# A change to a kernel

A Trainium2 kernel in Tile. Each change is traced through the code before it is run; then its result is given, and at the end why.

## The inputs

From the reference program:

~~~python
D_MODEL = 1024
BATCH = 1
SEQ = 512
DEPTH = 2
DEC_BATCH = 8
DEC_SEQ = 8
PAST_LEN = 4096
PAGE_SIZE = 128
N_EVEN = (DEPTH + 1) // 2
N_ODD = DEPTH // 2
MIX_HALF = D_MODEL // 2
A_WIDTH = MIX_HALF
CONV_W = 3
B_KDIM = 128
B_VDIM = 128
B_HEADS = MIX_HALF // B_VDIM
C_KDIM = 128
C_VDIM = 128
C_HEADS = MIX_HALF // C_VDIM
D_HDIM = 64
D_HEADS = MIX_HALF // D_HDIM
D_WIDTH = D_HEADS * D_HDIM
D_W_RANK = 64
D_A_RANK = 64
D_G_RANK = 128
D_FF = ((8 * D_MODEL // 3 + 127) // 128) * 128
N_MEM = 256
X_HEADS = 4
X_HDIM = D_MODEL // X_HEADS
CHUNK = 64
NORM_EPS = 1e-6
RWKV_GN_EPS = 64e-5
ROPE_BASE = 10000.0
EVEN_SIZES = (A_WIDTH, A_WIDTH, A_WIDTH, B_HEADS * B_KDIM, B_HEADS * B_KDIM, B_HEADS * B_VDIM, B_HEADS * B_VDIM)
C_SIZES = (C_HEADS * C_KDIM, C_HEADS * C_KDIM, C_HEADS * C_VDIM, C_HEADS * C_VDIM)
D_SIZES = (D_WIDTH, D_WIDTH, D_WIDTH, D_W_RANK, D_A_RANK, D_G_RANK)
EVEN_IN = sum(EVEN_SIZES)
C_IN = sum(C_SIZES)
D_IN = sum(D_SIZES)
ODD_IN = C_IN + D_IN
~~~

The reference program's inputs, by name, type and shape:

~~~text
x_prompt: float32 [1, 512, 1024]
x_sample: float32 [8, 8, 1024]
state_conv: float32 [1, 8, 2, 512]
state_hgrn: float32 [1, 8, 4, 128, 128]
state_ret: float32 [1, 8, 4, 128, 128]
state_rwkv: float32 [1, 8, 8, 64, 64]
state_shift: float32 [1, 8, 1792]
cache_mem_k: float32 [2, 8, 256, 4, 256]
cache_mem_v: float32 [2, 8, 256, 4, 256]
mem_prompt: float32 [1, 256, 1024]
ffn1_norm: float32 [2, 1024]
ffn1_w_gu: float32 [2, 1024, 5632]
ffn1_w_down: float32 [2, 2816, 1024]
mix_norm: float32 [2, 1024]
even_w_in: float32 [1, 1024, 3584]
even_w_out: float32 [1, 1024, 1024]
conv_w: float32 [1, 3, 512]
hgrn_lb: float32 [2, 512]
hgrn_gnorm: float32 [1, 512]
odd_w_in: float32 [1, 1024, 3840]
odd_w_out: float32 [1, 1024, 1024]
ret_gnorm: float32 [1, 512]
rwkv_mu: float32 [1, 1792]
rwkv_w0: float32 [1, 512]
rwkv_w2: float32 [1, 64, 512]
rwkv_a0: float32 [1, 512]
rwkv_a2: float32 [1, 64, 512]
rwkv_g2: float32 [1, 128, 512]
rwkv_k_k: float32 [1, 512]
rwkv_k_a: float32 [1, 512]
rwkv_r_k: float32 [1, 8, 64]
rwkv_lnx_g: float32 [1, 512]
rwkv_lnx_b: float32 [1, 512]
xattn_norm: float32 [2, 1024]
mem_norm: float32 [2, 1024]
xattn_wq: float32 [2, 1024, 1024]
xattn_wkv: float32 [2, 1024, 2048]
xattn_wo: float32 [2, 1024, 1024]
ffn2_norm: float32 [2, 1024]
ffn2_w_gu: float32 [2, 1024, 5632]
ffn2_w_down: float32 [2, 2816, 1024]
final_norm: float32 [1024]
~~~

## The kernel

This version passes the check below. Parts that the changes do not touch are left out, as marked.

~~~python
import math
from contextlib import ExitStack
import ml_dtypes
import numpy as np
import concourse.bass as bass
import concourse.tile as tile
from concourse import mybir
F32 = mybir.dt.float32
F32R = mybir.dt.float32r
U8 = mybir.dt.uint8
BF16 = mybir.dt.bfloat16
AF = mybir.ActivationFunctionType
ALU = mybir.AluOpType
AX = mybir.AxisListType
P = 128
D = 1024
KD = D // P
TP = 512
NB = 8
TS = 8
T = TP + NB * TS
TH = T // 2
FF = 2816
KF = FF // P
# ... lines 25 to 51 left out
def shape_constants():
# ... lines 53 to 62 left out
    for nm, C, n in (('', 128, 128), ('_s', 8, 64)):
# ... lines 64 to 70 left out
        out['kdec' + nm], out['kinv' + nm] = kd, kc
        if not nm:
# ... lines 73 to 81 left out
        same = (k[:, None] // C) == (k[None, :] // C)
# ... lines 83 to 105 left out
    for n, s in enumerate(LEVELS):
        same = (i[:, None] // (2 * s)) == (i[None, :] // (2 * s))
        lv[:, n + 1] = same & ((i[:, None] // s) % 2 == 0) & ((i[None, :] // s) % 2 == 1)
    return out, msk, rope, lv.reshape(P, -1)
def pack(parts, dtype):
    off, w = {}, 0
    for k, v in parts.items():
        off[k] = (w, v.shape[1])
        w += v.shape[1]
    return off, np.ascontiguousarray(np.concatenate([v.astype(dtype) for v in parts.values()], 1))
def constants():
# ... lines 117 to 119 left out
    _, rblob = pack(rope, np.float32)
    return o1, o2, {'c_blob': blob, 'c_mask': mblob, 'c_rope': rblob, 'c_level': level}
COFF, MOFF, CARR = constants()
class Net:
    def __init__(self, ctx, tc, a, o):
        self.tc, self.nc, self.a, self.o = tc, tc.nc, a, o
        sb = lambda n, b: ctx.enter_context(tc.tile_pool(name=n, bufs=b))
        self.cp = sb("const", 1)
        self.wp = sb("weights", 2)
        self.kp = sb("chunks", 1)
        self.sp = sb("small", 4)
        self.dp = ctx.enter_context(tc.tile_pool(name="dram", bufs=1, space=bass.MemoryType.DRAM))
        self.pd = ctx.enter_context(tc.tile_pool(name="pd", bufs=2, space=bass.MemoryType.PSUM))
        self.pm = ctx.enter_context(tc.tile_pool(name="pm", bufs=4, space=bass.MemoryType.PSUM))
        self.bufs = dict(m=7, g0=6, g1=6, t0=3, t1=3)
        self.n = 0
        self.tmp = 't'
        self.lane = 0
    def nm(self, s):
        self.n += 1
        return f"{s}{self.n}"
    def ct(self, tag, dt=F32):
        if tag in ('g', 't'):
            tag += str(self.lane)
        return self.kp.tile([P, T], dt, tag=tag, bufs=self.bufs[tag], name=self.nm(tag))
    def ct2(self, lane, dt=F32):
        return self.kp.tile([P, 2, T], dt, tag=f"x{lane}", bufs=4, name=self.nm("x"))
    def pair(self, dt=F32):
        return self.kp.tile([P, 2, T], dt, tag="y", bufs=6, name=self.nm("y"))
    def two(self, paired, dt=F32R):
        if not paired:
            return self.ct('m', dt), self.ct('m', dt)
        t = self.pair(dt)
        return t[:, 0], t[:, 1]
    def tt(self):
        return self.ct(self.tmp)
    def small(self, w, dt=F32, tag=None, bufs=4):
        if tag == 'S0':
            return self.sp.tile([P, w], dt, tag=tag, bufs=bufs, name=self.nm("S0"))
        return self.sp.tile([P, w], dt, tag=f"{tag or 's'}_{w}_{self.lane}", bufs=bufs, name=self.nm("s"))
    def psd(self):
        return self.pd.tile([P, 2, 512], F32, tag="d", name=self.nm("pd"))
    def psm(self, lane=None):
        lane = self.lane if lane is None else lane
        return self.pm.tile([P, 512], F32, tag=f"m{lane}", bufs=2, name=self.nm("pm"))
    @staticmethod
    def v2(ap):
        return ap.rearrange("p (a n) -> p a n", a=2)
# ... lines 168 to 173 left out
    def setup(self):
        nc, a = self.nc, self.a
        self.cblob = self.cp.tile([P, COFF['qdec'][0]], F32, name="cblob")
        self.mblob = self.cp.tile(list(CARR['c_mask'].shape), BF16, name="mblob")
# ... lines 178 to 188 left out
    def setup_rest(self):
# ... lines 190 to 195 left out
        lv = self.ct('m').bitcast(BF16)[:, :8 * P]
# ... lines 197 to 201 left out
    def run(steps):
        for _ in steps:
            pass
    def raw(self):
        return self.wp.tile([P, 2048], F32, tag="raw", bufs=2, name=self.nm("raw"))
    def load_x(self):
        nc, a = self.nc, self.a
        rows = [a['x_prompt'][0, t:t + P] for t in range(0, TP, P)] + [a['x_sample'].rearrange("b t d -> (b t) d")]
        for i, src in enumerate(rows):
            n = src.shape[0]
            r = self.ct2(i % 2)[:n, :, :512]
            nc.sync.dma_start(r, src.rearrange("p (g d) -> p g d", g=2))
            for g in range(2):
# ... lines 215 to 221 left out
                else:
                    nc.scalar.copy(dst, ps)
    def load_vecs(self, tag, names, queue):
        nc, a = self.nc, self.a
        raw = self.ct('m')[:, :P]
        vec = self.cp.tile([P, 16 if tag == 'n' else P], F32, tag=f"vc{tag}", name=f"vec{tag}")
        r = 0
        for n in names:
            ap = a[n]
            while len(ap.shape) > 1:
                ap = ap.rearrange("a b ... -> (a b) ...")
            ap = ap.rearrange("(r p) -> r p", p=P)
            k = ap.shape[0]
            queue.dma_start(raw[r:r + k], ap)
            self.vo[n] = (vec, r)
            r += k
        ps = self.psm()
        nc.tensor.transpose(ps[:, :r], raw[:r], self.ident[:r, :r])
        nc.scalar.copy(vec[:, :r], ps[:, :r])
# ... lines 241 to 243 left out
    def unit(self, *srcs, ksplit=False):
        nc = self.nc
        nk = srcs[0].shape[0] // P
        cols = sum(s.shape[1] for s in srcs)
        raw = self.raw()[:, :nk * cols].rearrange("p (k f) -> p k f", k=nk)
        c = 0
        for s in srcs:
            nc.sync.dma_start(raw[:, :, c:c + s.shape[1]], s.rearrange("(k p) f -> p k f", p=P))
            c += s.shape[1]
        out = []
        if ksplit:
            for k in range(0, nk, nk // 2):
                h = self.wp.tile([P, nk // 2, cols], F32R, tag="wh", bufs=3, name=self.nm("wh"))
                l = self.wp.tile([P, nk // 2, cols], F32R, tag="wl", bufs=3, name=self.nm("wl"))
                nc.scalar.copy(h, raw[:, k:k + nk // 2])
                nc.vector.tensor_sub(l, raw[:, k:k + nk // 2], h.bitcast(F32))
                out.append((h, l))
            return out
        step = 1024 // nk // P * P
        for c in range(0, cols, step):
            n = nk * step
            h = self.wp.tile([P, 1024], F32R, tag="wh", bufs=3, name=self.nm("wh"))
            l = self.wp.tile([P, 1024], F32R, tag="wl", bufs=3, name=self.nm("wl"))
            h, l = (t[:, :n].rearrange("p (k f) -> p k f", k=nk) for t in (h, l))
            nc.scalar.copy(h, raw[:, :, c:c + step])
            nc.vector.tensor_sub(l, raw[:, :, c:c + step], h.bitcast(F32))
            out += [(h[:, :, m:m + P], l[:, :, m:m + P]) for m in range(0, step, P)]
        return out
    def mm3(self, w, xin):
        nc = self.nc
        wh, wl = w
        ps = self.psd()
        nk = len(xin)
        for k, (xh, xl) in enumerate(xin):
            for w, xs in ((wh, (xh, xl)), (wl, (xh,))):
                for xi, x in enumerate(xs):
                    for hf in range(2):
                        nc.tensor.matmul(
# ... lines 282 to 318 stand in the diff
        for j in range(n):
# ... lines 320 to 349 stand in the diff
            self.xf, self.late = {}, []
            for f in self.TOKENS_EARLY + self.TOKENS_LATE:
                h, l = (self.kp.tile([P, 2 * T], F32R, tag="y", bufs=6, name=self.nm("y")) if f in self.TOKENS_LATE else
                        self.kp.tile([P, 2 * T], F32R, tag=f"x{i}", bufs=4, name=self.nm("x")) for i in range(2))
                self.xf[f] = tuple(t.rearrange("p (j t) -> p j t", j=4) for t in (h, l))
        if c % 2 == 0:
            return
        j = c // 2
# ... lines 358 to 364 stand in the diff
                nc.scalar.copy(h, src)
                nc.vector.tensor_sub(l, src, h.bitcast(F32))
            else:
                nc.scalar.activation(h, src, AF.Identity, scale=g)
                nc.vector.scalar_tensor_tensor(l, src, g, h.bitcast(F32), ALU.mult, ALU.subtract)
# ... lines 370 to 385 stand in the diff
                r()
            self.late = []
    def split(self, x, tag='y'):
        if tag == 'y':
            t = self.pair(F32R)
            h, l = t[:, 0], t[:, 1]
        else:
            h, l = self.ct(tag, F32R), self.ct(tag, F32R)
        self.nc.scalar.copy(h, x)
        self.nc.vector.tensor_sub(l, x, h.bitcast(F32))
        return h, l
    def norm_chunk(self, c, name, base, squares=True, late=False):
        nc = self.nc
        x = self.xT[:, c]
        g = self.vec(name, base + c)
        if c == 0:
            self.xn = []
            self.acc = self.kp.tile([P, T], F32, tag="acc", bufs=1, name=self.nm("acc"))
        if name[:3] == 'ffn':
            self.token_forms(c, name, base, late)
        elif name != 'final_norm':
            t = self.ct2(c % 2, F32R)
            h, l = t[:, 0], t[:, 1]
            nc.scalar.activation(h, x, AF.Identity, scale=g)
            nc.vector.scalar_tensor_tensor(l, x, g, h.bitcast(F32), ALU.mult, ALU.subtract)
            self.xn.append((h, l))
        else:
# ... lines 413 to 416 left out
            self.xn.append(h)
        if squares:
            self.square(c, nc.vector if name == 'final_norm' and c == KD - 1 else nc.gpsimd)
    def square(self, c, eng):
# ... lines 421 to 423 left out
        if c:
            eng.tensor_add(self.acc, self.acc, sq)
    TOK = (0, 128, 256, 384, 448)
    def token_sums(self, sq, rhs):
        g = rhs.shape[1]
        ps = self.psm()
        for i, t0 in enumerate(self.TOK):
            self.nc.tensor.matmul(ps[:, i * g:(i + 1) * g], sq[:, t0:t0 + P], rhs)
        return ps[:, :5 * g]
    def inv_rms(self, sq, rhs, scale, eps):
        ps = self.token_sums(sq, rhs)
        rs = self.small(ps.shape[1])
        self.rsqrt(rs, ps, scale, eps)
        return rs
    def rsqrt(self, rs, x, scale, eps):
        nc = self.nc
        w = x.shape[1]
        ms, st, t = (self.small(w, tag=n, bufs=2) for n in ("ms", "st", "nt"))
        if scale is None:
            nc.vector.tensor_scalar(ms, x, 1e-24, None, ALU.max)
            nc.scalar.activation(st, ms, AF.Sqrt)
        else:
            nc.scalar.activation(st, x, AF.Sqrt, scale=scale, bias=eps)
            nc.vector.tensor_scalar(ms, x, scale, eps, ALU.mult, ALU.add)
        nc.vector.reciprocal(rs, st)
        nc.vector.tensor_mul(t, rs, rs)
        nc.vector.tensor_mul(t, t, ms)
        nc.vector.tensor_scalar(t, t, -0.5, 1.5, ALU.mult, ALU.add)
        nc.vector.tensor_mul(rs, rs, t)
    def inv_rms_all(self, sq, lhsT, scale, eps, out, t):
        nc = self.nc
        ps = [self.psm(), self.psm()]
        half = [slice(0, TH), slice(TH, T)]
        for hf, hs in enumerate(half):
            nc.tensor.matmul(ps[hf][:, :TH], lhsT, sq[:, hs])
            nc.scalar.activation(t[:, hs], ps[hf][:, :TH], AF.Ln, scale=scale, bias=self.eps[:, int(eps != EPS):][:, :1])
        nc.scalar.activation(out, t, AF.Exp, scale=-0.5)
        nc.vector.scalar_tensor_tensor(t, out, -0.5 * scale, out, ALU.mult, ALU.mult)
        for hf, hs in enumerate(half):
            nc.vector.scalar_tensor_tensor(t[:, hs], ps[hf][:, :TH], eps / scale, t[:, hs], ALU.add, ALU.mult)
        nc.vector.scalar_tensor_tensor(out, t, 1.5, out, ALU.add, ALU.mult)
        return out
    def norm_finish(self):
        self.rstd = self.kp.tile([P, T], F32, tag="rstd", bufs=1, name=self.nm("rstd"))
        self.inv_rms_all(self.acc, self.cst('one').to_broadcast([P, P]), 1.0 / D, EPS, self.rstd, self.tt())
    def ffn(self, l, which, nxt, begin=None, then=None):
        nc = self.nc
        gu, dn = self.a[f'ffn{which}_w_gu'][l], self.a[f'ffn{which}_w_down'][l]
# ... lines 472 to 515 stand in the diff
        return t
    def half_tanh(self, ps):
        nc = self.nc
        z, t = self.tt(), self.tt()
        nc.vector.tensor_mul(self.v2(z), ps, self.v2(self.rstd_h))
        nc.scalar.activation(t, z, AF.Tanh)
        return z, t
    def silu_of(self, ps):
        z, t = self.half_tanh(ps)
        out = self.ct('m')
        self.nc.vector.scalar_tensor_tensor(out, t, 1.0, z, ALU.add, ALU.mult)
        return out
    def half_rstd(self):
        self.rstd_h = self.kp.tile([P, T], F32, tag="acc", bufs=1, name=self.nm("rh"))
        self.nc.scalar.mul(self.rstd_h, self.rstd, 0.5)
    def token_major(self, x, tag, scale=None, sample=True):
        nc = self.nc
        ps = self.psm()
        if not isinstance(x, list):
            x = [x[:, c * P:min(T, (c + 1) * P)] for c in range(5)]
        for c in range(4):
            if isinstance(x[c], tuple):
                for r, half in enumerate(x[c]):
                    nc.tensor.matmul(ps[r * 64:(r + 1) * 64, c * P:(c + 1) * P], half, self.ident)
            else:
                nc.tensor.transpose(ps[:, c * P:(c + 1) * P], x[c], self.ident)
        v = self.ct(tag)
        if scale is None:
            nc.scalar.copy(v[:, :TP], ps)
# ... lines 545 to 547 left out
    def token_major_s(self, x, scale=None):
        nc = self.nc
        ps = self.psm()
        nc.tensor.transpose(ps[:64, :P], x, self.ident)
        v = self.small(P, tag="tok", bufs=3)
        if scale is None:
            nc.scalar.copy(v[:64], ps[:64, :P])
# ... lines 555 to 557 left out
    def linear_heads(self, h, att, atts, qh, ktok, kstok, vtok, vstok, dec, dec_s, s_in, s_out, p_out):
        nc = self.nc
        o = self.ct('g')
        S = None
        for c in range(4):
# ... lines 563 to 567 left out
            nc.scalar.copy(o[:, cs], ps[:, :P])
# ... lines 569 to 573 left out
            else:
                nc.vector.scalar_tensor_tensor(Sn, S, dec(c), pu[:, :P], ALU.mult, ALU.add)
# ... lines 576 to 578 left out
        for hf in range(2):
            s0.append(self.small(512, tag="S0", bufs=2).rearrange("p (b v) -> p b v", b=4))
            nc.sync.dma_start(s0[hf], s_in[hf * 4:(hf + 1) * 4].rearrange("b k v -> k b v"))
        ps = self.psm()
        nc.tensor.matmul(ps[:, :64], vstok[:64], atts[:64])
        pi = self.psm()
        for b in range(NB):
            nc.tensor.matmul(pi[:, b * TS:(b + 1) * TS], s0[b // 4][:, b % 4], qh[:, TP + b * TS:TP + (b + 1) * TS])
        nc.scalar.copy(o[:, TP:], ps[:, :64])
        nc.vector.tensor_add(o[:, TP:], o[:, TP:], pi[:, :64])
        shp = [64, 4, P]
        for hf in range(2):
            bs = slice(hf * 4, (hf + 1) * 4)
            vm = self.ct('g')[:64, :512].rearrange("p (b v) -> p b v", b=4)
# ... lines 593 to 596 left out
            if isinstance(dec_s, float):
                nc.gpsimd.tensor_scalar(s0[hf], s0[hf], dec_s, None, ALU.mult)
            else:
                nc.gpsimd.tensor_mul(s0[hf], s0[hf], dec_s[:, bs].unsqueeze(2).to_broadcast([P, 4, P]))
            sv = s0[hf].rearrange("p b v -> p (b v)")
            nc.vector.tensor_add(sv, sv, pu)
            nc.sync.dma_start(s_out[bs].rearrange("b k v -> k b v"), s0[hf])
        return o
    def head_norm(self, o, gn, sg):
        nc = self.nc
        sq = self.ct('g')
        nc.scalar.activation(sq, o, AF.Square)
        rs = self.inv_rms_all(sq, self.cst('one').to_broadcast([P, P]), 1.0 / P, EPS, self.ct('g'), self.tt())
# ... lines 610 to 612 left out
    def gla(self, h, q, f, k, vt):
        nc, a, o_ = self.nc, self.a, self.o
        vtok, vstok = vt
        R, att = self.ct('g'), self.ct('g')
        for li in range(8):
            s = LEVELS[li - 1] if li else 0
            n = T if s <= 4 else TP
            if li:
                w = lambda t: t[:, :n].rearrange("p (b two s) -> p b two s", two=2, s=s)
                Z = self.ct('g')
                zv, qv, kv, fv, rv = w(Z), w(q), w(k), w(f), w(R)
                nc.vector.tensor_mul(zv[:, :, 1], qv[:, :, 1], fv[:, :, 1])
                if s == 1:
                    nc.scalar.copy(zv[:, :, 0], kv[:, :, 0])
                else:
                    nc.vector.tensor_mul(zv[:, :, 0], kv[:, :, 0], rv[:, :, 0])
# ... lines 629 to 646 left out
            if li:
                shp = [P, n // (2 * s), s]
                if s == 1:
                    nc.scalar.activation(rv[:, :, 1], fv[:, :, 0], AF.Copy, scale=0.0, bias=1.0)
                    nc.scalar.copy(rv[:, :, 0], fv[:, :, 1])
# ... lines 652 to 661 left out
    def even_mixer(self, filler, nxt):
        nc, a, o = self.nc, self.a, self.o
        self.tmp = 't'
# ... lines 665 to 670 left out
        mx, e0, e1, c1, c0 = (lb[:, i] for i in range(5))
# ... lines 672 to 675 left out
        nc.vector.tensor_add(c1, e0, e1)
        nc.vector.reciprocal(c1, c1)
        nc.vector.tensor_mul(mx, e0, c1)
        nc.vector.tensor_scalar(c1, mx, -0.5, 0.5, ALU.mult, ALU.add)
        nc.vector.tensor_scalar(c0, mx, 0.5, 0.5, ALU.mult, ALU.add)
        nc1 = e0
        nc.vector.tensor_scalar(nc1, mx, 0.5, -0.5, ALU.mult, ALU.add)
        col = lambda g, h: w_in[:, g * 512 + h * P:g * 512 + (h + 1) * P]
        def proj(h):
            self.lane = h % 2
            uf, uq = self.unit(col(4, h), col(3, h))
            _, t = self.half_tanh(self.mm3(uf, xn))
            fk = self.pair()
            f, k = fk[:, 0], fk[:, 1]
            nc.vector.tensor_scalar(f, t, c1[:, h:h + 1], c0[:, h:h + 1], ALU.mult, ALU.add)
            nc.vector.tensor_scalar(k, t, nc1[:, h:h + 1], c1[:, h:h + 1], ALU.mult, ALU.add)
            q = self.silu_of(self.mm3(uq, xn))
            ui, ug = self.unit(col(5, h), col(6, h))
            vt = self.token_major(self.col_scale(self.mm3(ui, xn)), 'm')
            sg = self.silu_of(self.mm3(ug, xn))
            return q, f, k, vt, sg
        def mix(h, q, f, k, vt, sg):
            self.lane = h % 2
            heads.append(self.head_norm(self.gla(h, q, f, k, vt), self.vec('hgrn_gnorm', h), sg))
# ... lines 700 to 703 left out
        self.lane = 1
# ... lines 705 to 707 left out
        st = self.vec('state_conv', 0, 64).rearrange("p (b t c) -> p b t c", b=NB, t=2)
        for hp in range(2):
            uv, uc, ub = (self.unit(w_in[:, g * 512 + hp * 256:g * 512 + (hp + 1) * 256]) for g in (0, 2, 1))
            for j in range(2):
                ch = 2 * hp + j
                v = self.col_scale(self.mm3(uv[j], xn))
                c = self.col_scale(self.mm3(uc[j], xn))
# ... lines 715 to 718 left out
                nc.gpsimd.tensor_copy(xs[:, :, :2], st[:, :, :, ch])
# ... lines 720 to 727 left out
                for i in (1, 2):
                    nc.vector.scalar_tensor_tensor(cv[:, :TP], ext[:, i:i + TP], w[i], cv[:, :TP], ALU.mult, ALU.add)
                    nc.vector.scalar_tensor_tensor(s8(cv), xs[:, :, i:i + TS], w[i], s8(cv), ALU.mult, ALU.add)
                b = self.col_scale(self.mm3(ub[j], xn))
                y = self.tt()
                nc.vector.tensor_mul(y, b, cv)
                y_a[ch] = self.split(y)
        ps = self.psm()
# ... lines 736 to 741 left out
        self.lane = 0
        self.out_proj(w_out[:512], [y_a[c] for c in range(4)], None)
        p = proj(3)
        self.lane = 0
# ... lines 746 to 748 left out
        self.lane = 0
# ... lines 750 to 754 left out
        for c0 in range(0, D, cols):
# ... lines 756 to 779 left out
        ps = self.psm()
# ... lines 781 to 793 left out
    def shift_mix(self, ps, ci, dst):
# ... lines 795 to 799 left out
        st = self.vec('state_shift', 0, 112).rearrange("p (b c) -> p b c", b=NB)
# ... lines 801 to 803 left out
            dst = self.kp.tile([P, T], F32, tag="rstd", bufs=1, name="sgd")
# ... lines 805 to 810 left out
        for hf in range(2):
# ... lines 812 to 828 left out
        for hs, ps in self.halves(self.cst('bo64'), sq):
# ... lines 830 to 844 left out
        for hs, ps in self.halves(wa[:64], self.la[:64]):
            nc.scalar.activation(lw[:, hs], ps, AF.Tanh, scale=0.5, bias=self.lh[:, j:j + 1])
        nc.vector.tensor_scalar(lw, lw, LOG_DECAY / 2, LOG_DECAY / 2, ALU.mult, ALU.add)
        for hs, ps in self.halves(wa[64:], self.la[64:]):
# ... lines 849 to 863 left out
        for hf in range(2):
# ... lines 865 to 871 left out
        for hs, ps in self.halves(self.cst('bo64'), bonus):
# ... lines 873 to 877 left out
        return dict(ar=ar, ars=ars, tb=a, tk=tk, v=v, bonus=bonus, E=E)
# ... lines 879 to 888 left out
    def by_token(self, x, dst, last=None):
        nc = self.nc
        ps = self.psm()
# ... lines 892 to 906 left out
    def blocks(self, A, X, work):
        nc = self.nc
        B, Y, tmp = work[:72, :256], work[:72, 256:512], work[:72, 512:]
# ... lines 910 to 933 left out
    def inverse(self, A, diag, X, XT, Y):
        nc = self.nc
        c8 = lambda t: t[:, :TP].rearrange("p (c i) -> p c i", i=64)
        full = lambda t: lambda c, q: t[:, c * 64:(c + 1) * 64]
        half = lambda t: lambda c, q: t[q.start // 64][:, c * 64:(c + 1) * 64]
        m4 = self.cst('b16')
        for par, (q, eng) in enumerate(zip(self.Q, (nc.vector, nc.gpsimd))):
# ... lines 941 to 945 left out
        def product(f, g):
            return self.pairs(8, lambda c, q: (f(c, q), g(c, q)), self.psm())
# ... lines 948 to 963 left out
    def delta(self, j, d):
        nc, a_, o_ = self.nc, self.a, self.o
        Q = self.Q
        ar, ars, tb, tk, E = d['ar'], d['ars'], d['tb'], d['tk'], d['E']
        ch = lambda t, c, q: t[q, c * 64:(c + 1) * 64]
        ta = lambda c: ar[c // 4][:, c % 4 * P:c % 4 * P + 64] if c < 8 else ars[:, :64]
# ... lines 970 to 994 left out
        kt, vp, bt, at = S('x3'), [S('x4'), d['v']], S('t1'), S('t2')
        vt = lambda c, q: vp[q.start // 64][:, c * 64:(c + 1) * 64]
        full = lambda t, c: t[:, c * 64:(c + 1) * 64]
# ... lines 998 to 1001 left out
        ps = self.psm()
# ... lines 1003 to 1009 left out
        ps = self.pairs(8, lambda c, q: (full(kt, c), vt(c, q)), self.psm())
# ... lines 1011 to 1014 left out
        XT, Y = [S('x1'), S('x3')], S('x5')
# ... lines 1016 to 1018 left out
        def split_heads(dst, last):
            def put(cs, ps):
                for par, q in enumerate(Q):
                    nc.scalar.copy(last(par)[q] if cs.start else dst[par][q, cs], ps[q])
# ... lines 1023 to 1029 left out
        for c in range(8):
# ... lines 1031 to 1042 left out
            nxt = Z[:, (c + 1) * 64:(c + 2) * 64]
# ... lines 1044 to 1051 left out
        ps = self.psm()
# ... lines 1053 to 1057 left out
        ps = self.psm()
# ... lines 1059 to 1066 left out
        ps = self.pairs(1, lambda _, q: (ut[:, 64:], self.ident[:, q]), self.psm())
        for par, q in enumerate(Q):
            nc.vector.tensor_add(U[par][q, TP:], U[par][q, TP:], ps[q])
        ps = self.psm()
# ... lines 1071 to 1074 left out
        ps = self.psm()
        shp = [64, NB, 64]
        for n, (lhs, src, x) in enumerate(((k8, vp, S('x1')), (bt[:, TP:], U, S('x3')))):
# ... lines 1078 to 1085 left out
        s3 = s0.rearrange("p (b v) -> p b v", b=NB)
        nc.gpsimd.tensor_mul(s3, s3, E[:, 8:].unsqueeze(2).to_broadcast([P, NB, 64]))
        ps = self.psm()
# ... lines 1089 to 1096 left out
    def delta_out(self, j, d):
        nc = self.nc
        o, S = d['o'], self.slots
        g2 = self.small(P, tag="wa", bufs=1)
        nc.sync.dma_start(g2, self.a['rwkv_g2'][0, :, j * P:(j + 1) * P])
        vec = lambda n: self.vec('rwkv_' + n, j)
        for hs, ps in self.halves(self.cst('bo64'), o):
# ... lines 1104 to 1110 left out
        for hs, ps in self.halves(g2, self.sgd):
            nc.vector.tensor_mul(y[:, hs], o[:, hs], ps)
        return y
    def odd_mixer(self, filler, nxt):
        nc, a, o = self.nc, self.a, self.o
        self.tmp = 't'
        self.lane = 0
# ... lines 1118 to 1131 left out
        raw, ds, yd = {}, {}, {}
        self.slot = [{}, {}]
# ... lines 1134 to 1152 left out
        def gate():
            ug, = self.unit(w_in[:, 3712:3840])
            self.sgd = self.shift_mix(self.mm3(ug, xn), 13, None)
            nc.scalar.activation(self.sgd, self.sgd, AF.Tanh, scale=0.5)
            nc.vector.tensor_scalar(self.sgd, self.sgd, 0.5, 0.5, ALU.mult, ALU.add)
            ps = self.psm()
            nc.tensor.transpose(ps[:126, :P], self.sh, self.ident)
            sht = self.small(P, tag="tok", bufs=3)
            nc.scalar.copy(sht[:126], ps[:126, :P])
            nc.sync.dma_start(o['shift_p'][0, 0].rearrange("(c p) -> c p", p=P), sht[:14])
            nc.sync.dma_start(o['shift_s'][0].rearrange("b (c p) -> (b c) p", p=P), sht[14:126])
# ... lines 1164 to 1171 left out
        self.lane = 0
# ... lines 1173 to 1179 left out
        self.lane = 0
# ... lines 1181 to 1196 left out
        self.lane = 0
# ... lines 1198 to 1200 left out
    def mem_stats(self):
        nc = self.nc
        raw = self.raw()
# ... lines 1204 to 1206 left out
        parts = self.small(4)
# ... lines 1208 to 1215 left out
    def wkv(self, l):
        nc, a, o = self.nc, self.a, self.o
        raw = self.raw()
        nc.sync.dma_start(raw.rearrange("p (m d) -> p m d", m=2), a['mem_prompt'][0].rearrange("(m p) d -> p m d", p=P))
        mem = []
        for c in range(0, KD, 4):
            ps = self.psd()
            for k in range(4):
                for m in range(2):
                    nc.tensor.transpose(ps[:, k // 2, (k % 2 * 2 + m) * P:(k % 2 * 2 + m + 1) * P],
                                        raw[:, m * D + (c + k) * P:m * D + (c + k + 1) * P], self.ident)
            for k in range(4):
# ... lines 1228 to 1232 left out
                nc.vector.scalar_tensor_tensor(lo[:, ks], ps[:, k // 2, ks], g, h[:, ks].bitcast(F32), ALU.mult,
                                               ALU.subtract)
                mem.append((h[:, ks], lo[:, ks]))
            yield
        w = a['xattn_wkv'][l]
        for u in range(8):
            parts = self.unit(w[:, u * 256:(u + 1) * 256], ksplit=True)
            st = self.small(512, tag="st", bufs=1)
            ps = self.psd()
            for k in range(KD):
                wh, wl = (t[:, k % 4] for t in parts[k // 4])
                mh, ml = mem[k]
                for m in range(2):
                    ms = slice(m * P, (m + 1) * P)
                    nc.tensor.matmul(ps[:, m, :256], mh[:, ms], wh, start=(k == 0), stop=False)
                    nc.tensor.matmul(ps[:, m, :256], ml[:, ms], wh, start=False, stop=False)
                    nc.tensor.matmul(ps[:, m, :256], mh[:, ms], wl, start=False, stop=(k == KD - 1))
            for m in range(2):
                nc.scalar.activation(st[:, m * 256:(m + 1) * 256], ps[:, m, :256], AF.Identity,
                                     scale=self.mem_rs[:, m:m + 1])
            yield
            dst = o['mem_k_p' if u < 4 else 'mem_v_p'][l, 0, :, u % 4].rearrange("(m p) d -> p m d", p=P)
            nc.sync.dma_start(dst, st.rearrange("p (m d) -> p m d", m=2))
    def load_keys(self, src):
        raw = self.raw().rearrange("p (m d) -> p m d", m=2)
        self.nc.sync.dma_start(raw, src.rearrange("(m p) h d -> p m (h d)", p=P))
        return raw
    def load_values(self, src):
        out = []
        for m in range(2):
            t = self.ct2(m)[:, :, :512]
            self.nc.sync.dma_start(t, src[m * P:(m + 1) * P].rearrange("m (g h) d -> m g (h d)", g=2))
            out.append(t)
        return lambda m, c, n: out[m][:, c // 4, (c % 4) * P:(c % 4) * P + n]
    def keys_T(self, raw, tag, split=False):
        nc = self.nc
        out = []
        for g in range(2):
            kt = self.wp.tile([P, 1024], F32R if split else F32, tag=tag, bufs=3, name=self.nm("kt"))
            ps = self.psd()
            for i in range(4):
                for m in range(2):
                    c = 2 * i + g
                    nc.tensor.transpose(ps[:, i // 2, (i % 2) * MEM + m * P:(i % 2) * MEM + (m + 1) * P],
                                        raw[:, m, c * P:(c + 1) * P], self.ident)
            if split:
                lo = [self.ct('t1', F32R)[:, :512] for _ in range(2)] if g else [
                    t for w in [self.wp.tile([P, 1024], F32R, tag=tag, bufs=3, name=self.nm("kl"))]
# ... lines 1281 to 1283 left out
                out.append((kt, lo))
            else:
                nc.scalar.copy(kt[:, :512], ps[:, 0])
                nc.vector.tensor_copy(kt[:, 512:], ps[:, 1])
                out.append(kt)
        if split:
# ... lines 1290 to 1294 left out
        nc.vector.tensor_reduce(mx, ps, AX.X, ALU.max, negate=True)
        nc.scalar.activation(dst, ps, AF.Exp, bias=mx, accum_out=sm)
        nc.vector.reciprocal(r, sm)
        return r
    def split_to(self, h, l, ps):
        self.nc.scalar.copy(h, ps)
        self.nc.vector.tensor_sub(l, ps, h.bitcast(F32))
    def xattn(self, l, nxt):
        nc, a, o = self.nc, self.a, self.o
        self.tmp = 't'
        self.lane = 0
        self.norm_finish()
        rs = self.ct('t')
        nc.scalar.mul(rs, self.rstd, 1.0 / 16)
        q = []
        qs = self.ct('t')[:, :512].rearrange("p (c t) -> p c t", c=KD)
        for m0 in range(0, KD, 2):
            u = self.unit(a['xattn_wq'][l][:, m0 * P:(m0 + 2) * P])
            for j in range(2):
                t = self.ct('g')
                nc.vector.tensor_mul(self.v2(t), self.mm3(u[j], self.xn), self.v2(rs))
                nc.gpsimd.tensor_copy(qs[:, m0 + j], t[:, TP:])
                q.append([x[:, :TP] for x in self.two(m0 < 6)])
                self.split_to(*q[-1], t[:, :TP])
        kt = self.keys_T(self.load_keys(o['mem_k_p'][l, 0]), "wl", True)
        raw = self.load_keys(o['mem_v_p'][l, 0])
        v = []
        for m in range(2):
            v.append([self.ct2(m, F32R)[:, :, :512] for _ in range(2)])
            self.split_to(*v[m], raw[:, m].rearrange("p (g d) -> p g d", g=2))
        pairs = ((0, 0), (0, 1), (1, 0))
        out = {}
        def prompt_head(h):
            self.lane = 0
            pr = [self.ct('g')[:, :512].rearrange("p (t m) -> p t m", t=2) for _ in range(2)]
# ... lines 1330 to 1338 left out
            for m in range(2):
# ... lines 1340 to 1342 left out
                pT.append([self.ct('g', F32R)[:, :TP], self.ct('t', F32R)[:, :TP]])
                self.split_to(*pT[m], ps)
            for d in range(2):
# ... lines 1346 to 1351 left out
                out[c] = self.two(h > 0) if c != 1 else (self.ct('m', F32R), self.ct('g1', F32R))
                self.split_to(*(t[:, :TP] for t in out[c]), ps)
        so = []
        def sample_group(b):
            self.lane = 1
            g, j = divmod(b, 4)
            ks = self.keys_T(self.load_keys(a['cache_mem_k'][l, b]), "wh")
# ... lines 1359 to 1364 left out
            pr = self.ct('g')
# ... lines 1366 to 1370 left out
            nc.scalar.copy(pr[:, MEM:2 * MEM], ps[:, :MEM])
# ... lines 1372 to 1378 left out
            if j == 0:
                so.append(self.small(512, tag="S0", bufs=2)[:, :MEM])
                nc.vector.tensor_scalar(so[g], ps, r, None, ALU.mult)
            else:
                nc.vector.scalar_tensor_tensor(so[g], ps, r, so[g], ALU.mult, ALU.add)
# ... lines 1384 to 1387 left out
        self.lane = 1
# ... lines 1389 to 1396 left out
        self.lane = 0
        xs = [out[c] for c in range(KD)]
        for m0 in range(0, KD, 2):
            u = self.unit(a['xattn_wo'][l][:, m0 * P:(m0 + 2) * P])
            for j in range(2):
                self.add_x(m0 + j, self.mm3(u[j], xs), 1.0)
                nxt(m0 + j)
    def add_x(self, c, ps, s):
        x = self.v2(self.xT[:, c])
        self.nc.vector.scalar_tensor_tensor(x, ps, s, x, ALU.mult, ALU.add)
    def norm_all(self, name, base):
        for c in range(KD):
            self.norm_chunk(c, name, base, False)
        for c in range(KD):
            self.square(c, self.nc.gpsimd if c % 3 == 1 else self.nc.vector)
    def finish(self):
        nc, o = self.nc, self.o
        self.lane = 0
        rs = self.inv_rms(self.acc, self.cst('one'), 1.0 / D, self.eps[:, 0:1])
        for i, t0 in enumerate((0, 128, 256, 384, 512)):
            n = min(P, T - t0)
            col = rs[:, i:i + 1]
            if i in (2, 3):
                self.lane = 3 - i
                ps = [self.psm(), self.psm()]
            else:
                ps = self.psd()
                ps = [ps[:, 0], ps[:, 1]]
            for c in range(KD):
                nc.tensor.transpose(ps[c // 4][:n, (c % 4) * P:(c % 4 + 1) * P], self.xn[c][:, t0:t0 + n], self.ident)
            y = self.ct2(i % 2)[:, :, :512] if i < 4 else self.raw()[:, :D].rearrange("p (a d) -> p a d", a=2)
            if n == 64:
                half = self.small(1)
                nc.vector.tensor_copy(half[:64], col[64:])
                col = half
            nc.scalar.activation(y[:n, 0], ps[0][:n], AF.Identity, scale=col[:n])
# ... lines 1433 to 1438 stand in the diff
        after = lambda name, l: lambda c: n.norm_chunk(c, name, l * KD)
        n.setup()
        n.ffn(0, 1, after('mix_norm', 0), lambda: n.norm_all('ffn1_norm', 0), n.setup_rest)
        n.even_mixer(lambda: n.wkv(0), after('xattn_norm', 0))
        n.xattn(0, lambda c: n.norm_chunk(c, 'ffn2_norm', 0, late=True))
        n.ffn(0, 2, after('ffn1_norm', 1))
        n.ffn(1, 1, after('mix_norm', 1))
        n.odd_mixer(lambda: n.wkv(1), after('xattn_norm', 1))
        n.xattn(1, lambda c: n.norm_chunk(c, 'ffn2_norm', KD, late=True))
        n.ffn(1, 2, after('final_norm', 0))
        n.finish()
def kernel(**inputs):
    import concourse.bacc as bacc
    from concourse.bass_utils import run_bass_kernel_spmd
    nc = bacc.Bacc("TRN2", target_bir_lowering=False, num_devices=1)
    arrays = {k: np.ascontiguousarray(inputs[k]) for k in IN_SHAPES}
    arrays.update(CARR)
    a = {k: nc.dram_tensor(k, v.shape, mybir.dt.from_np(v.dtype), kind="ExternalInput").ap() for k, v in arrays.items()}
    o = {k: nc.dram_tensor(k, s, F32, kind="ExternalOutput").ap() for k, s in OUT_SHAPES.items()}
    with tile.TileContext(nc) as tc:
        network(tc, a, o)
    r = run_bass_kernel_spmd(nc, [arrays], core_ids=[0]).results[0]
    return tuple(r[k] for k in OUT_SHAPES)
~~~

## The check

Each version is built for the chip and then run in the instruction-level simulator with its race detector on. The run must end, and the outputs must be finite and agree with the reference within bounds. A version can fail by a data race, a semaphore race, a deadlock, NaN or inf, wrong values, a read of memory that it has not written, or a refusal by the build. The simulator fills memory that was never written with NaN and refuses most reads of bytes that still belong to an earlier tile. Tile gives a tile its slot at its first write; tiles of one tag take their slots in the order in which the code first writes them, while other ready work may be reordered; a deadlock over slots is found when the kernel is built.

## Change 1, to the kernel above

~~~diff
--- before.py
+++ after.py
@@ -282,37 +282,7 @@
                             ps[:, hf, :TH], w[:, k], x[:, hf * TH:(hf + 1) * TH],
                             start=(k == 0 and w is wh and xi == 0), stop=(k == nk - 1 and w is wl))
         return ps[:, :, :TH]
-    TOKENS_EARLY, TOKENS_LATE = ('B11', 'T2', 'T3', 'T1'), ('T4', 'B21', 'B22')
-    def form(self, src, n):
-        nc = self.nc
-        nj = src.shape[1]
-        t = self.wp.tile([P, 1024], F32R, tag=("wh", "wl")[n % 2], bufs=3, name=self.nm("wf"))
-        h, l = (t[:, i * nj * P:(i + 1) * nj * P].rearrange("p (j f) -> p j f", j=nj) for i in range(2))
-        nc.scalar.copy(h, src)
-        nc.vector.tensor_sub(l, src, h.bitcast(F32))
-        return h, l
-    def unit_forms(self, *srcs):
-        nc = self.nc
-        nk = srcs[0].shape[0] // P
-        raw = self.raw()[:, :nk * 256].rearrange("p (k f) -> p k f", k=nk)
-        c = 0
-        for s in srcs:
-            nc.sync.dma_start(raw[:, :, c:c + s.shape[1]], s.rearrange("(k p) f -> p k f", p=P))
-            c += s.shape[1]
-        v = raw.rearrange("p (j two) f -> p two j f", two=2)
-        a11, a12, a21, a22 = v[:, 0, :, :P], v[:, 1, :, :P], v[:, 0, :, P:], v[:, 1, :, P:]
-        s3 = self.ct('t1')[:, :nk * 64].rearrange("p (j f) -> p j f", f=P)
-        nc.gpsimd.tensor_sub(s3, a21, a11)
-        nc.gpsimd.tensor_add(a21, a21, a22)
-        yield self.form(a11, 0)
-        nc.gpsimd.tensor_sub(a11, a21, a11)
-        yield self.form(a11, 1)
-        yield self.form(s3, 0)
-        yield self.form(a21, 1)
-        nc.gpsimd.tensor_sub(a11, a12, a11)
-        yield self.form(a22, 0)
-        yield self.form(a11, 1)
-        yield self.form(a12, 0)
+    TOKENS_EARLY, TOKENS_LATE = ('B11', 'T1', 'B21', 'T4'), ('T2', 'B22', 'T3')
     def product(self, ps, w, x, more=False):
         (wh, wl), (xh, xl) = w, x
         n = wh.shape[1]
@@ -320,30 +290,6 @@
             for i, (a, b) in enumerate(((wh, xh), (wh, xl), (wl, xh))):
                 self.nc.tensor.matmul(ps, a[:, j], b[:, j], start=(not more and j + i == 0),
                                       stop=(j == n - 1 and i == 2), skip_group_check=more)
-    def seven(self, forms, x, put):
-        nc = self.nc
-        w = lambda: next(forms)
-        ps = self.psd()
-        a, d = ps[:, 0, :TH], ps[:, 1, :TH]
-        s, s_ = self.v2(self.ct('t0')), self.ct('t0')
-        p1, u2, u3 = s[:, 0], s[:, 1], s_[:, :TH]
-        self.product(a, w(), x['B11'])
-        nc.vector.tensor_copy(p1, a)
-        b = self.psm(0)[:, :TH]
-        self.product(b, w(), x['T2'])
-        nc.vector.tensor_add(u2, b, p1)
-        c = self.psm(1)[:, :TH]
-        self.product(c, w(), x['T3'])
-        nc.vector.tensor_add(u3, c, u2)
-        self.product(d, w(), x['T1'])
-        put(1, 1, d, u3)
-        e = self.psm(0)[:, :TH]
-        self.product(e, w(), x['T4'])
-        put(1, 0, e, u3)
-        self.product(d, w(), x['B22'], True)
-        self.product(a, w(), x['B21'], True)
-        put(0, 1, d, u2)
-        put(0, 0, a, None)
     def token_forms(self, c, name, base, late):
         nc = self.nc
         if c == 0:
@@ -358,7 +304,7 @@
         (x11, x12), (x21, x22) = ((self.xT[:, k, :TH], self.xT[:, k, TH:]) for k in (c - 1, c))
         g1, g2 = self.vec(name, base + c - 1), self.vec(name, base + c)
         ta, tb = self.v2(self.ct('g1')), self.v2(self.ct('t0'))
-        t1, t4, t2, t3 = ta[:, 0], ta[:, 1], tb[:, 0], tb[:, 1]
+        t1, t2, t4, t3 = ta[:, 0], ta[:, 1], tb[:, 0], tb[:, 1]
         def put(f, src, g):
             h, l = (t[:, j] for t in self.xf[f])
             if g is None:
@@ -370,16 +316,16 @@
         nc.vector.tensor_sub(t1, x12, x11)
         put('B11', x11, g1)
         nc.scalar.activation(t1, t1, AF.Identity, scale=g1)
+        put('T1', t1, None)
+        put('B21', x21, g2)
         nc.vector.scalar_tensor_tensor(t2, x22, g2, t1, ALU.mult, ALU.subtract)
-        put('T2', t2, None)
-        nc.vector.scalar_tensor_tensor(t3, x11, g1, t2, ALU.mult, ALU.subtract)
-        put('T3', t3, None)
-        put('T1', t1, None)
         nc.vector.scalar_tensor_tensor(t4, x21, g2, t2, ALU.mult, ALU.subtract)
+        put('T4', t4, None)
         def rest():
-            put('T4', t4, None)
-            put('B21', x21, g2)
+            put('T2', t2, None)
             put('B22', x22, g2)
+            nc.vector.scalar_tensor_tensor(t3, x11, g1, t2, ALU.mult, ALU.subtract)
+            put('T3', t3, None)
         self.late.append(rest)
         if c == KD - 1 or not late:
             for r in self.late:
@@ -472,44 +418,49 @@
         if begin:
             begin()
         self.norm_finish()
-        x, r = self.xf, self.v2(self.rstd)
+        r = self.v2(self.rstd)
         self.tmp = 'g'
+        st = Stream(self)
         parts = [(0, 6), (6, 12), (12, 18), (18, 22)]
         for pi, (c0, c1) in enumerate(parts):
             hid = []
             for m0 in range(c0, c1, 2):
-                z = [self.ct('g') for _ in range(2)]
-                zv = [self.v2(t) for t in z]
-                def gate(n, t, ps, u):
-                    if u is None:
-                        nc.vector.tensor_mul(zv[n][:, t], ps, r[:, t])
+                z = []
+                def gate(n, t, a, b, z=z):
+                    if not z:
+                        z += [self.ct('g') for _ in range(2)]
+                    zv = self.v2(z[n])[:, t]
+                    if b is None:
+                        nc.vector.tensor_mul(zv, a, r[:, t])
                     else:
-                        nc.vector.tensor_add(zv[n][:, t], ps, u)
-                        nc.gpsimd.tensor_mul(zv[n][:, t], zv[n][:, t], r[:, t])
-                self.seven(self.unit_forms(gu[:, m0 * P:(m0 + 2) * P]), x, gate)
-                for t in z:
-                    nc.scalar.activation(t, t, AF.Silu)
-                    nc.gpsimd.tensor_mul(t, t, self.rstd)
-                h = [self.ct('g') for _ in range(2)]
-                hv = [self.v2(t) for t in h]
-                def up(n, t, ps, u):
-                    if u is None:
-                        nc.vector.tensor_mul(hv[n][:, t], ps, zv[n][:, t])
+                        (nc.gpsimd if n and t else nc.vector).tensor_add(zv, a, b)
+                        nc.gpsimd.tensor_mul(zv, zv, r[:, t])
+                def gated(z=z):
+                    for t in z:
+                        nc.scalar.activation(t, t, AF.Silu)
+                    for t in z:
+                        nc.gpsimd.tensor_mul(t, t, self.rstd)
+                def up(n, t, a, b, z=z):
+                    zv = self.v2(z[n])[:, t]
+                    if b is None:
+                        nc.vector.tensor_mul(zv, a, zv)
                     else:
-                        nc.vector.tensor_add(hv[n][:, t], ps, u)
-                        nc.vector.tensor_mul(hv[n][:, t], hv[n][:, t], zv[n][:, t])
-                self.seven(self.unit_forms(gu[:, (KF + m0) * P:(KF + m0 + 2) * P]), x, up)
-                for t in h:
-                    hid.append(self.split(t, 'm' if len(hid) < 3 else 'g1'))
-                if then and m0 == 2:
-                    then()
+                        eng = nc.gpsimd if n and t else nc.vector
+                        s = self.v2(self.ct('t0'))[:, 0]
+                        eng.tensor_add(s, a, b)
+                        eng.tensor_mul(zv, s, zv)
+                def done(z=z, hid=hid):
+                    for t in z:
+                        hid.append(self.split(t, 'm' if len(hid) < 3 else 'g1'))
+                st.seven(gu[:, m0 * P:(m0 + 2) * P], self.xf, gate, gated, 3)
+                st.seven(gu[:, (KF + m0) * P:(KF + m0 + 2) * P], self.xf, up, done, 5,
+                         then if m0 == 2 else None)
             for m0 in range(0, KD, 2):
-                ud = self.unit(dn[c0 * P:c1 * P, m0 * P:(m0 + 2) * P])
-                for j in range(2):
-                    ps = self.mm3(ud[j], hid)
+                def add(j, ps, m0=m0, last=pi == len(parts) - 1):
                     self.add_x(m0 + j, ps, 0.5)
-                    if pi == len(parts) - 1:
-                        nxt(m0 + j)
+                    return (lambda: nxt(m0 + j)) if last else None
+                st.full(dn[c0 * P:c1 * P, m0 * P:(m0 + 2) * P], hid, c1 - c0, add, first=m0 == 0)
+        st.emit()
     def col_scale(self, ps):
         t = self.tt()
         self.nc.vector.tensor_mul(self.v2(t), ps, self.v2(self.rstd))
@@ -1433,6 +1384,156 @@
             nc.vector.tensor_scalar(y[:n, 1], ps[1][:n], col[:n], None, ALU.mult)
             dst = o['y_prompt'][0, t0:t0 + n] if n == P else o['y_sample'].rearrange("b t d -> (b t) d")
             nc.sync.dma_start(dst.rearrange("p (a d) -> p a d", a=2), y[:n])
+class Stream:
+    RING = 6
+    def __init__(self, net):
+        self.net, self.nc, self.tc = net, net.nc, net.tc
+        self.jobs, self.units = [], []
+        self.last, self.nform = {}, 0
+    def unit(self, src, first):
+        u = dict(src=src, first=first)
+        self.units.append(u)
+        return u
+    def load(self, u):
+        src = u['src']
+        nk = src.shape[0] // P
+        raw = self.net.raw()[:, :nk * 256].rearrange("p (k f) -> p k f", k=nk)
+        self.nc.sync.dma_start(raw, src.rearrange("(k p) f -> p k f", p=P))
+        u['raw'] = raw
+    def sums(self, u):
+        nc, net = self.nc, self.net
+        v = u['raw'].rearrange("p (j two) f -> p two j f", two=2)
+        a11, a12, a21, a22 = v[:, 0, :, :P], v[:, 1, :, :P], v[:, 0, :, P:], v[:, 1, :, P:]
+        s1, s2, s3, s4 = (net.ct(t)[:, :512].rearrange("p (j f) -> p j f", f=P) for t in ('g', 't1', 't1', 't1'))
+        nc.gpsimd.tensor_add(s1, a21, a22)
+        nc.gpsimd.tensor_sub(s2, s1, a11)
+        nc.gpsimd.tensor_sub(s4, a12, s2)
+        nc.gpsimd.tensor_sub(s3, a21, a11)
+        u['forms'] = [a11, s1, a12, a22, s2, s4, s3]
+    def form(self, src):
+        net = self.net
+        nj = src.shape[1]
+        self.nform += 1
+        t = net.wp.tile([P, 2, 512], F32R, tag=("wh", "wl")[self.nform % 2], bufs=3, name=net.nm("wf"))
+        h, l = (t[:, i, :nj * P].rearrange("p (j f) -> p j f", j=nj) for i in range(2))
+        self.nc.scalar.copy(h, src)
+        self.nc.vector.tensor_sub(l, src, h.bitcast(F32))
+        return h, l
+    def seven(self, src, x, put, done, early, then=None):
+        nc, net = self.nc, self.net
+        u = self.unit(src, len(self.jobs))
+        u['seven'] = True
+        d = {}
+        bank = lambda n, lane: d.setdefault(n, (net.psm(lane) if lane < 2 else net.psd()[:, 0])[:, :TH])
+        def tmp():
+            if 'p1' not in d:
+                s = net.v2(net.ct('t0'))
+                d['p1'], d['u2'] = s[:, 0], s[:, 1]
+                s = net.v2(net.ct('t0'))
+                d['p5'], d['u3'] = s[:, 0], s[:, 1]
+        def p1():
+            tmp()
+            nc.scalar.copy(d['p1'], d['a'])
+        def u3():
+            nc.vector.tensor_add(d['u3'], d['c'], d['u2'])
+        order = [('B11', 'a', 0), ('T1', 'd', 0), ('B21', 'a', 0), ('T4', 'e', 1), ('T2', 'b', 1), ('B22', 'd', 0),
+                 ('T3', 'c', 2)]
+        posts = {1: [p1], 2: [lambda: nc.scalar.copy(d['p5'], d['d'])],
+                 5: [lambda: nc.vector.tensor_add(d['u2'], d['b'], d['p1'])],
+                 6: [lambda: put(0, 1, d['d'], d['u2'])],
+                 7: [u3, lambda: put(1, 0, d['e'], d['u3']), lambda: put(1, 1, d['p5'], d['u3'])], 8: [done]}
+        posts.setdefault(early, []).append(lambda: put(0, 0, d['a'], None))
+        for i, (f, b, lane) in enumerate(order):
+            def run(w, i=i, f=f, b=b, lane=lane):
+                more = b in d
+                net.product(bank(b, lane), w, x[f], more)
+            self.jobs.append(dict(make=lambda i=i: self.form(u['forms'][i]), cost=1, run=run,
+                                  posts=posts if i == 0 else {}, unit=u, then=then if i == 6 else None))
+    def full(self, src, xin, nk, add, first):
+        nc, net = self.nc, self.net
+        u = self.unit(src, len(self.jobs))
+        for j in range(2):
+            d = {}
+            def make(j=j):
+                src = u['raw'][:, :, j * P:(j + 1) * P]
+                h, l = (net.wp.tile([P, 1024], F32R, tag=tag, bufs=3, name=net.nm("wf"))[:, :nk * P]
+                        .rearrange("p (j f) -> p j f", j=nk) for tag in ("wh", "wl"))
+                nc.scalar.copy(h, src)
+                nc.vector.tensor_sub(l, src, h.bitcast(F32))
+                return h, l
+            def run(w, k0=0, k1=nk, d=d):
+                if not k0:
+                    d['ps'] = net.psd()
+                ps = d['ps']
+                for k in range(k0, k1):
+                    (wh, wl), (xh, xl) = w, xin[k]
+                    for i, (a, b) in enumerate(((wh, xh), (wh, xl), (wl, xh))):
+                        for hf in range(2):
+                            nc.tensor.matmul(ps[:, hf, :TH], a[:, k], b[:, hf * TH:(hf + 1) * TH],
+                                             start=(k + i == 0), stop=(k == nk - 1 and i == 2))
+            self.jobs.append(dict(make=make, cost=2, run=run, unit=u, then=None, part=first, nk=nk,
+                                  posts={1: [lambda j=j, d=d: add(j, d['ps'][:, :, :TH])]}))
+    def pin(self, fn, *args):
+        block = self.nc.cur_bb.bb.instructions
+        n = len(block)
+        r = fn(*args)
+        for i in list(block[n:]):
+            e = str(i.engine)
+            if 'SP' in e:
+                continue
+            p = self.last.get(e)
+            if p is not None:
+                self.tc.add_manual_dep(i, p, mybir.DependencyInfo(mybir.DependencyClass.NoSync,
+                                                                  mybir.DependencyReason.DATA), reason="stream order")
+            self.last[e] = i.name
+        return r
+    def emit(self):
+        jobs, units = self.jobs, self.units
+        n, k = len(jobs), 0
+        made, due = [], []
+        nload = nsum = 0
+        def make(running):
+            nonlocal nload, nsum
+            while len(made) < n and sum(x['cost'] for x in jobs[running:len(made) + 1]) <= self.RING:
+                j = len(made)
+                while nload < len(units) and (nload < 2 or j >= units[nload - 1]['first']):
+                    self.load(units[nload])
+                    nload += 1
+                while nsum < nload and units[nsum]['first'] <= j + 3:
+                    if 'seven' in units[nsum]:
+                        self.pin(self.sums, units[nsum])
+                    nsum += 1
+                made.append(self.pin(jobs[j]['make']))
+        def post(k):
+            now = sorted((p for p in due if p[0] <= k), key=lambda p: p[0])
+            due[:] = [p for p in due if p[0] > k]
+            for _, fn in now:
+                after = self.pin(fn)
+                if callable(after):
+                    after()
+        def add(k):
+            due.extend((k + off, fn) for off, fns in jobs[k]['posts'].items() for fn in fns)
+        make(0)
+        while k < n:
+            job = jobs[k]
+            if job.get('part'):
+                mid = max(1, job['nk'] - 2)
+                for g in range(2):
+                    self.pin(jobs[k + g]['run'], made[k + g], 0, mid)
+                    post(k + g)
+                for g in range(2):
+                    self.pin(jobs[k + g]['run'], made[k + g], mid, job['nk'])
+                    add(k + g)
+                k += 1
+            else:
+                self.pin(job['run'], made[k])
+                add(k)
+            post(k)
+            if job['then']:
+                job['then']()
+            make(k)
+            k += 1
+        post(n + 9)
 def network(tc, a, o):
     with ExitStack() as ctx:
         n = Net(ctx, tc, a, o)
~~~

### Trace

1. The diff, hunk by hunk.
- `TOKENS_EARLY/LATE` is reordered; `form` and `unit_forms` leave `Net`.
- `Net.seven` goes, and with it the `psd` pair that held `a` and `d`.
- `token_forms`: the views t1, t2, t4, t3 over the `g1` and `t0` tiles are permuted. T1, B21 and T4 are put at once; T2, B22 and T3 in `rest`.
- `ffn` queues jobs on a `Stream`. Tags are `g0` (z), `t0`, `m`/`g1` (hid) and `psd`.
- `Stream` is new: `raw` (2 slots), `wh`/`wl` (3 each), `t0` and `t1` (3 each), `g0` (6), PSUM tags m0, m1 and d. `pin` chains the instructions of each engine except SP in emission order.

2. Are the seven products still the right ones? The old pairs were a11·B11, s2·T2, s3·T3, s1·T1, a22·T4, s4·B22 and a12·B21. The new list `[a11, s1, a12, a22, s2, s4, s3]` meets `B11, T1, B21, T4, T2, B22, T3`. The pairs agree. u2 = b + p1, u3 = c + u2, (0,1) = d + u2 after B22, (1,0) = e + u3, and (1,1) = p5 + u3, where p5 is the copy of d before B22. The algebra holds. In `token_forms`, t4 reads t2 after t2 is written, and t3 is still g1·x11 − t2.

3. Does accumulation survive? `a` and `d` sit in separate m0 banks. The first product starts with `start=True` on its own bank, and the second has `more=True`, hence `start=False`, with the bits set over the same 288 columns. No other group starts in those banks in between. p5's copy at offset 2 precedes B22 at job 5. Values are right.

4. PSUM slots, with a seven unit starting at job f. `a` is last read at offset 3 or 5, and the next `a` comes at f+7. `d` is last read at offset 6, and the next comes at f+8. `e` is read at 7 with its next at f+10; `b` at 5 with its next at f+11. `c` is read at 7, before the next c. No PSUM slot is wanted before its old reader is emitted.

5. Ring slots `wh`/`wl`. `make(k)` admits jobs while the costs from k sum to at most 6. Singles alternate tags and a full job takes one of each: 5 singles give at most 3 in a tag, 1 single and 2 fulls give 3, 3 singles and 1 full give 3. Three slots are enough.

6. Raw tiles. Unit u is loaded when j reaches the first job of unit u−1, so every form of unit u−2 is already made. Two slots do.

7. Full jobs before `hid` is complete. The first full starts at f+7 while `done` is posted at f+8. The `part` branch runs k = 0..3 for both jobs, `post(k + 1)` fires `done`, then 4..5 run. With nk = 4 the split is at 2. Both fulls are already made, since 1+2+2 = 5 ≤ 6. This closes.

8. Operand rules. The Pool adds run only for n = t = 1, where a is `p5` and b is `u3`, both SBUF. The Trainium skill's PSUM page bars GpSimd from PSUM, and no Pool operand here is PSUM.

9. `then` at m0 = 2 runs `setup_rest`, mostly left out. Its visible `ct('m')` meets four live `m` tiles out of seven. Nothing can be said of its unseen lines.

10. The `t1` slots. `sums` draws `('g', 't1', 't1', 't1')`, and `bufs` gives `t1=3`. First writes are s2, s4, s3. So each seven unit fills all three slots, freed only by its forms at indices 4 (s2), 5 (s4) and 6 (s3). Are the next unit's sums emitted before those forms?

11. First trips. Gate unit G0 has jobs 0–6, up unit U0 7–13, gate unit G1 14–20. `make(0)` makes 0..5. At j = 4, `units[nsum]['first'] <= j + 3` is 7 ≤ 7, so U0's sums are emitted before form 4. Their last Pool write needs form 6, emitted at `make(1)`. Between stand only forms 4 and 5, run 0, run 1 and the `p1` copy on ACT, none of which waits on a Pool instruction behind those sums. By reordering across engines this closes for U0.

12. Next trip. After job 6, `make(6)` reaches j = 11 and 14 ≤ 14, so G1's sums are pinned on Pool: s1, s2', s4', s3'. The slots are held by U0. s2' needs form 11, s4' needs form 12, s3' needs form 13. Then in emission order:
- form 11; run 7;
- post(7), offset 7 of G0: u3, `put(1, 0, ...)` with DVE add and `nc.gpsimd.tensor_mul(zv, zv, r[:, t])`, and `put(1, 1, ...)` with Pool add and Pool mul. These Pool instructions are chained after s3'.
- `make(7)`: form 12; run 8;
- post(8), offset 8 of G0: `gated`, whose `nc.scalar.activation(t, t, AF.Silu)` on z[1] reads what those Pool muls write;
- `make(8)`: form 13, whose `self.nc.scalar.copy(h, src)` is chained on ACT after the Silu.

13. Can any edge be bypassed? s3' (Pool) waits for the third `t1` slot, held by U0's s3 until form 13 has read it. Form 13's ACT copy waits for the Silu through `self.last[e]`. The Silu waits for the Pool mul by data. The Pool mul waits for s3' through the Pool chain. That is a closed loop. Free reordering cannot help, because `pin` fixes both engines' order, and "Activation" and "Pool" names do not hit the `'SP' in e` skip. `bufs` gives `t1=3`, so no extra `t1` slot exists. The old `unit_forms` drew a single `t1` tile and had no such chains.

14. Remaining places: `t0` needs two tiles per unit and one rotating for `up`; p5/u3 are last read at offset 7 and the next `tmp()` comes at offset 8, so that closes.

15. Weighing. Algebra, PSUM groups, ring and raw slots hold. The `t1` loop is met in the first FFN at G1's sums, on every schedule, since each edge is either data, slot or pinned order. Deadlocks over slots are found at build, before any value is computed. The forecast is a deadlock.

Verdict before the run: it deadlocks (chance of passing: 4 in 100).

### Result

The version deadlocked.

~~~text
DeadlockException: Deadlock detected!
Tile S0906_5700 (needed by I-5701, InstDMACopy from kernel.py::532) is waiting for a slot of tag 'S0' of pool 'small' (bufs=2); all of that tag's slots are held by S0827_5258, S0828_5260.
Tile s3185_20531 (needed by I-20532, InstDMACopy from kernel.py::727) is waiting for a slot of tag 'wa_128_0' of pool 'small' (bufs=1); all of that tag's slots are held by s3063_19815.
Tile s3246_20889 (needed by I-20890, InstDMACopy from kernel.py::727) is waiting for a slot of tag 'wa_128_1' of pool 'small' (bufs=1); all of that tag's slots are held by s3124_20173.
Tile raw125_665 (needed by I-666, InstDMACopy from kernel.py::1401) is waiting for a slot of tag 'raw' of pool 'weights' (bufs=2); all of that tag's slots are held by raw74_378, raw97_519.
Tile t187_452 (needed by I-457, InstTensorTensor from kernel.py::1411) is waiting for a slot of tag 't1' of pool 'chunks' (bufs=3); all of that tag's slots are held by t164_320, t186_451, t188_453.
If the tiles on a line above must be live at the same time, raise bufs= for their tag or give some of them another tag.
  line 1559, in kernel: with tile.TileContext(nc) as tc:
~~~

## Trying a fix

Step 13 found it: t187_452, needed by I-457, is the next unit's s3, whose slot t164_320 still holds; t186_451 and t188_453 hold the other two. Sums must follow the previous unit's forms. `t3` similarly keeps each late pair's `t0` tile, four for three slots.

~~~diff
--- before.py
+++ after.py
@@ -305,5 +305,5 @@
         g1, g2 = self.vec(name, base + c - 1), self.vec(name, base + c)
         ta, tb = self.v2(self.ct('g1')), self.v2(self.ct('t0'))
-        t1, t2, t4, t3 = ta[:, 0], ta[:, 1], tb[:, 0], tb[:, 1]
+        t1, t2, t4, t3 = ta[:, 0], ta[:, 1], tb[:, 0], ta[:, 0]
         def put(f, src, g):
             h, l = (t[:, j] for t in self.xf[f])
@@ -1500,5 +1500,5 @@
                     self.load(units[nload])
                     nload += 1
-                while nsum < nload and units[nsum]['first'] <= j + 3:
+                while nsum < nload and units[nsum]['first'] <= j:
                     if 'seven' in units[nsum]:
                         self.pin(self.sums, units[nsum])
~~~

At `j` equal to a unit's first job, all seven earlier forms are already emitted, so the three `t1` slots free without waiting on later Pool work. The raw load still precedes the sums. Placing `t3` over the spent `t1` view frees `t0` after T4; four `g1` tiles fit six slots. No space is added. A second fault in left-out lines or a race remains possible. Chance of passing: 74 in 100.

The patched version passed the check.

The pass confirms the loop over `t1`. The patch cures it, giving up the three-job lead of `sums`; it adds some order, since s1, s2 and s4 could go earlier. "Sums must follow the previous unit's forms" is too strong: a free slot for s3 would also do. The `t3` edit was not tested alone: `token_forms` is not pinned, so its `rest` could still free `t0`. The patched version was not run on a chip.

## Why change 1 failed

The rule: when a slot wait sits inside pinned engine orders, the read that frees the slot has to be emitted earlier, or at least depend on nothing pinned behind the waiting write. It comes from the code's `bufs` and `pin` chains and from Tile's slot wait at first write. Before the change, `unit_forms` drew one `t1` tile per unit and no engine's order was pinned.

On a chip. The build stops while the instructions are being ordered, so no program exists and nothing reaches a chip.

The trace in hindsight. The forecast was right, and steps 10 to 13 decided it. The pass bears out that chain and settles, for the simulator, the algebra, the PSUM checks and the unseen `setup_rest` of step 9. The patched version keeps the cost limit of step 5 and the `t0` use of step 14, so its pass fits both counts. Step 14 counts only the stream's `t0` tiles, and left open those that `token_forms` holds until `rest` when `late` is set.

To carry over. When a change pins engine orders and emits writes ahead of the reads that free their slots, follow each such write's slot back to its readers and check that neither a reader nor anything pinned ahead of it waits on work pinned behind that write.
